# A change to a kernel

A Trainium2 kernel in raw Bass. Each change is traced through the code before it is run; then its result is given, and at the end why.

## The inputs

From the reference program:

~~~python
D_MODEL = 1024
BATCH = 1
SEQ = 256
DEPTH = 2
HEAD_DIM = 64
ROT_DIM = HEAD_DIM // 4
ROPE_THETA = 500000.0
NORM_EPS = 1e-6
Q_BLOCK = 128
D_FF = 2816
NEG_INF = -1e30
A_GROUPS = 4
A_CHUNK = 128
A_WIDTH = A_GROUPS * HEAD_DIM
B_HEADS = 12
B_KV_HEADS = 3
B_WIDTH = B_HEADS * HEAD_DIM
B_KV_WIDTH = B_KV_HEADS * HEAD_DIM
CMP_LEN = 32
CMP_STRIDE = 16
CMP_HIDDEN = 256
SLC_BLOCK = 64
SLC_TOPN = 8
WINDOW = 512
N_BRANCH = 3
FORCE_SCORE = 1e4
C_HEADS = 8
C_WIDTH = C_HEADS * HEAD_DIM
IDX_HEADS = 4
IDX_DIM = 32
IDX_ROT = IDX_DIM // 4
DSA_TOPK = 256
D_HEADS = 8
D_WIDTH = D_HEADS * HEAD_DIM
MOBA_BLOCK = 256
MOBA_TOPK = 3
EVEN_SPLITS = (2 * A_WIDTH, B_WIDTH) + (B_KV_WIDTH,) * 6 + (B_HEADS * N_BRANCH,)
ODD_SPLITS = (C_WIDTH, HEAD_DIM, HEAD_DIM, IDX_HEADS * IDX_DIM, IDX_DIM, IDX_HEADS, D_WIDTH, D_WIDTH, D_WIDTH)
EVEN_IN = sum(EVEN_SPLITS)
ODD_IN = sum(ODD_SPLITS)
MIX_OUT = A_WIDTH + B_WIDTH
N_EVEN = (DEPTH + 1) // 2
N_ODD = DEPTH // 2
DEPTH_2 = 1
def setup_inputs(seed=0):
    out = dict(first_inputs(seed))
    for name, value in second_inputs(seed + 1).items():
        if name != "x":
            out[name + "_2"] = value
    return out
def setup_inputs(seed=0):
    import zlib
    import numpy as np
    out = dict(_drawn_inputs(seed))
    spreads = {}
    factors = {'ev_cmp_pos_k': 4.312,
     'g_mix_2': 3.409,
     'w1_2': 3.445,
     'w2_2': 3.109,
     'a0_2': 3.999,
     'k_k_2': 62.1,
     'k_a_2': 2.902,
     'lnx_g_2': 58.16,
     'lnx_b_2': 40.218,
     'b_rgate_2': 34.49,
     'b_igate_2': 18.587,
     'g_ffn_2': 2.749,
     'b_rg_2': 6.04,
     'b_re_2': 27.786,
     'g_final_2': 28.014,
     'conv_b_2': 7.695,
     'b_ada_f_2': 3.105}
    for name, (base, spread) in spreads.items():
        noise = np.random.default_rng([zlib.crc32(name.encode()), seed]).standard_normal(out[name].shape)
        drawn = base * np.exp(spread * noise) if base else spread * noise
        out[name] = jnp.asarray(drawn.astype(out[name].dtype))
    for name, factor in factors.items():
        out[name] = (out[name] * factor).astype(out[name].dtype)
    return out
~~~

## The kernel

This version passes the check below. Parts that the changes do not touch are left out, as marked.

~~~python
from contextlib import ExitStack
import numpy as np
import concourse.bass as bass
from concourse import mybir
ALU = mybir.AluOpType
ACT = mybir.ActivationFunctionType
F32 = mybir.dt.float32
F32R = mybir.dt.float32r
I32 = mybir.dt.int32
U32 = mybir.dt.uint32
AX = mybir.AxisListType
P = 128
T = 256
D = 1024
NEG = -1e30
RING = 4
SLOT = 2048
SPLIT_TAGS = {a + b for a in ("f1_0", "f2_0", "f1_1", "f2_1", "moe") for b in "gud"} | {"evin", "odin", "win2"}
NAR = 30400
SRING = 5
UNITS = {"ffn": 11, "moe": 32}
def slot_order():
    o = []
    def units(tag, n):
        for u in range(n):
            o.extend([(tag + "g", u), (tag + "u", u), (tag + "d", u)])
    units("f1_0", 11)
    o.extend([("evin", g, a) for g in range(5) for a in range(2)])
    o.extend([("cmpk", 0), ("cmpk", 1), ("cmpv", 0), ("cmpv", 1)])
    o.extend([("evout", g) for g in range(4)])
    units("f2_0", 11)
    units("f1_1", 11)
    o.extend([("odin", g, a) for g in range(5) for a in range(2)])
    o.extend([("odout", g) for g in range(4)])
    units("f2_1", 11)
    o.extend([("ada", g) for g in range(32)])
    o.extend([("win2", g) for g in range(18)])
    o.extend([("pb", g) for g in range(2)] + [("pa", g) for g in range(2)])
    o.extend([("wout2", g) for g in range(4)])
    units("moe", 32)
    return o
COLS = [
# ... lines 43 to 50 left out
CONSTS = [
# ... lines 52 to 54 left out
def offsets(spec):
    at, out = 0, {}
    for n, w in spec:
        out[n] = (at, w)
        at += w
    return out, at
COFF, NCOL = offsets(COLS)
KOFF, NCON = offsets(CONSTS)
def const_array():
    a = np.zeros((P, NCON), np.float32)
    def put(n, v):
        o, w = KOFF[n]
        a[:v.shape[0], o:o + w] = v.reshape(v.shape[0], w)
# ... lines 68 to 93 left out
    def __init__(self, sem=None, val=None):
        self.sem, self.val, self.used = sem, val, False
class Prog:
    ENG = ("pe", "act", "dve", "pool", "sp")
    def __init__(self, nc, ctx):
        self.nc = nc
        self.q = {e: [] for e in self.ENG}
        self.sem = {e: ctx.enter_context(nc.semaphore("s_" + e)) for e in self.ENG}
        self.last = {e: None for e in self.ENG}
    def op(self, e, fn, after=(), chain=None):
        t = Tok(self.sem[e])
        after = [a for a in flat(after) if a is not None]
        if (chain if chain is not None else e in ("act", "dve", "pool")) and self.last[e] is not None:
            after.append(self.last[e])
        for a in after:
            a.used = True
        self.q[e].append((fn, after, t, 1))
        if fn is not None:
            self.last[e] = t
        return t
    def dma(self, e, fn, sem, val, after=()):
        t = Tok(sem, val)
        after = [a for a in flat(after) if a is not None]
        for a in after:
            a.used = True
        self.q[e].append((fn, after, t, 16))
        return t
# ... lines 121 to 143 left out
def flat(x):
    if x is None or isinstance(x, Tok):
        return [x] if x is not None else []
    out = []
    for y in x:
        out += flat(y)
    return out
def build(nc, W, S, K, XI, POS, OUT):
    with ExitStack() as ctx:
        def sb(name, shape, dt=F32):
            return ctx.enter_context(nc.sbuf_tensor(name, shape, dt))
# ... lines 155 to 158 left out
        cols = sb("cols", [P, NCOL])
        cons = sb("cons", [P, NCON])
        XT = sb("XT", [P, 8, T])
        SQ = sb("SQ", [P, 8, T])
        RS = sb("RS", [P, T])
        pos = sb("pos", [P, 2], I32)
        small = sb("small", [P, 512])
        with ExitStack() as c2:
            AR = c2.enter_context(nc.sbuf_tensor("AR", [P, NAR], F32))
        with ExitStack() as c2:
            HH = c2.enter_context(nc.sbuf_tensor("HH", [P, 8, T], F32R))
            HL = c2.enter_context(nc.sbuf_tensor("HL", [P, 8, T], F32R))
            AH = c2.enter_context(nc.sbuf_tensor("AH", [P, 4, T], F32R))
            AL = c2.enter_context(nc.sbuf_tensor("AL", [P, 4, T], F32R))
            AF = c2.enter_context(nc.sbuf_tensor("AF", [P, 4, T], F32))
            WGAP = c2.enter_context(nc.sbuf_tensor("WGAP", [P, NAR - 7168 - SRING * 4096], F32))
            WH = c2.enter_context(nc.sbuf_tensor("WH", [P, SRING, SLOT], F32R))
            WL = c2.enter_context(nc.sbuf_tensor("WL", [P, SRING, SLOT], F32R))
        ps = ctx.enter_context(nc.psum_tensor("ps", [P, 8, 512], F32))
        wsem = [ctx.enter_context(nc.semaphore(f"w{i}")) for i in range(RING)]
        isem = [ctx.enter_context(nc.semaphore(f"i{i}")) for i in range(5)]
        osem = ctx.enter_context(nc.semaphore("o"))
        def C(n, a=None, b=None):
            o, w = COFF[n]
            a, b = (0, w) if a is None else (a, b)
            return cols[:, o + a:o + b]
        def KC(n, a=None, b=None):
            o, w = KOFF[n]
            a, b = (0, w) if a is None else (a, b)
            return cons[:, o + a:o + b]
        ident = KC("ident")
        t_x = g.dma("act", lambda e: e.dma_start(XT[:, :, :], XI), isem[0], 16)
        t_k = g.dma("act", lambda e: e.dma_start(cons[:, :], K), isem[1], 16)
        t_c = g.dma("act", lambda e: e.dma_start(cols[:, :], S), isem[2], 16)
# ... lines 193 to 197 left out
        def load(after=()):
            n = st["load"]
            if n >= len(order):
                return
            st["load"] += 1
            freed[n] = g.dma("sp", lambda e, n=n: e.dma_start(ring[:, n % RING, :], W[n]),
                             wsem[n % RING], 16 * (n // RING + 1), after)
        for _ in range(RING):
            load()
        def take(key):
            n = st["take"]
            assert order[n] == key, (order[n], key)
            st["take"] += 1
            s = Slot()
            s.t, s.n = freed[n], n
            s.ap = ring[:, n % RING, :]
            return s
        read = {}
        def done(s, tok):
            read[s.n] = tok
            while st["load"] < len(order) and st["load"] - RING in read:
                load([read[st["load"] - RING]])
# ... lines 220 to 233 left out
        guard = [None]
        def split_upto():
            while sp_st["n"] < min(len(order_split), sp_st["on"]):
                n = sp_st["n"]
                if rprev[n] is not None and rprev[n] not in sread:
                    return
                i = order_split[n]
                if i != st["take"] or i not in freed:
                    return
                s = take(order[i])
                r = rpos[n]
                prev = sread.get(rprev[n])
                hs = []
                for q in range(4):
                    c = slice(q * 512, q * 512 + 512)
                    a = op("act", lambda e, c=c, r=r, s=s: e.activation(WH[:, r, c], s.ap[:, c], ACT.Copy), [s.t, prev, guard], chain=False)
                    b = op("dve", lambda e, c=c, r=r, s=s: e.tensor_tensor(WL[:, r, c], s.ap[:, c], WH[:, r, c].bitcast(F32), ALU.subtract),
                           [s.t, prev, guard, a], chain=False)
                done(s, b)
                stok[n] = b
                sp_st["n"] += 1
        class Pair:
            def __init__(self, h, l, n=None, t=None):
                self.h, self.l, self.n, self.t = h, l, n, t
            def view(self, f):
                return Pair(f(self.h), f(self.l), self.n, self.t)
        def enable(n_tags):
            sp_st["on"] = max([spos[i] for i in order_split if order[i][0] in n_tags]) + 1
            split_upto()
        def wtake(key):
            n = ssl.setdefault("n", 0)
            ssl["n"] = n + 1
            assert order[order_split[n]] == key, (key, order[order_split[n]])
            split_upto()
            r = rpos[n]
            return Pair(WH[:, r, :], WL[:, r, :], n, stok[n])
        def wdone(p, tok):
            sread[p.n] = tok
            split_upto()
        def mm3(out, A, B, start, stop, after=(), skip=False):
            op("pe", lambda e: e.matmul(out, A.h, B.h, start=start, stop=False, skip_group_check=skip), after)
            op("pe", lambda e: e.matmul(out, A.h, B.l, start=False, stop=False, skip_group_check=skip))
            return op("pe", lambda e: e.matmul(out, A.l, B.h, start=False, stop=stop, skip_group_check=skip))
        def mm(out, lhsT, rhs, start, stop, after=(), skip=False, tr=False):
            if tr:
                return op("pe", lambda e: e.transpose(out, lhsT, rhs), after)
            return op("pe", lambda e: e.matmul(out, lhsT, rhs, start=start, stop=stop, skip_group_check=skip), after)
        def tt(e, out, a, b, o, after=(), chain=None):
            return op(e, lambda q: q.tensor_tensor(out, a, b, o), after, chain)
        def ts(e, out, a, s1, s2, o0, o1=None, after=(), chain=None):
            if o1 is None:
                return op(e, lambda q: q.tensor_scalar(out, a, s1, None, o0), after, chain)
            return op(e, lambda q: q.tensor_scalar(out, a, s1, s2, o0, o1), after, chain)
        def rsq(out, a, after=(), pw=-0.5):
            x = act(out, a, ACT.Sqrt, [after, g.last["dve"]])
            if pw < 0:
                return op("dve", lambda q: q.reciprocal(out, out), [x])
            op("dve", None, [x], chain=False)
            return x
        def stt(out, a, s, b, o0, o1, after=(), chain=None):
            return op("dve", lambda q: q.scalar_tensor_tensor(out=out, in0=a, scalar=s, in1=b, op0=o0, op1=o1), after, chain)
        def act(out, a, f, after=(), chain=None, **kw):
            return op("act", lambda q: q.activation(out, a, f, **kw), after, chain)
        def cp(e, out, a, after=(), chain=None):
            if e == "act":
                return act(out, a, ACT.Copy, after, chain)
            return op(e, lambda q: q.tensor_copy(out, a), after, chain)
        bank = {i: [] for i in range(8)}
        def norm(gain, xtoks, eps, shift=None, gaintok=(), out=SQ, bk=7, outfree=(), split=True):
            tk = []
            for i in range(4):
                tk.append(act(SQ[:, 2 * i:2 * i + 2, :], XT[:, 2 * i:2 * i + 2, :], ACT.Square, [xtoks, t_k]))
            for k in range(8):
                m = mm(ps[:, bk, 0:T], KC("ones"), SQ[:, k, :], k == 0, k == 7, [tk[k // 2], bank[bk] if k == 0 else ()])
            a = ts("dve", RS[:, :], ps[:, bk, 0:T], 1.0 / D, eps, ALU.mult, ALU.add, [m])
            bank[bk] = [a]
            rsq(RS[:, :], RS[:, :], pw=-0.5)
            r = []
            for k in range(0, 8, 2):
                for kk in (k, k + 1):
                    x = stt(out[:, kk, :], XT[:, kk, :], gain[:, kk:kk + 1], RS[:, :], ALU.mult, ALU.mult, [t_c, gaintok, outfree], chain=kk == 0)
                    if shift is not None:
                        x = ts("dve", out[:, kk, :], out[:, kk, :], shift[:, kk:kk + 1], None, ALU.add, after=[gaintok, x], chain=False)
                if split:
                    y = cp("act", HH[:, k:k + 2, :], out[:, k:k + 2, :], [x, guard], chain=False)
                    z = tt("dve", HL[:, k:k + 2, :], out[:, k:k + 2, :], HH[:, k:k + 2, :].bitcast(F32), ALU.subtract, [y, guard], chain=False)
                    r += [(x, z)] * 2
                else:
                    r += [x] * 2
            return r
        HP = [Pair(HH[:, k, :], HL[:, k, :]) for k in range(8)]
        def units(tag, n, ht, scale_unit=None):
            firstw = [list(bank[b]) for b in range(4)]
            nb = 4 if scale_unit is None else 3
            used = {}
            readd = {}
            def down(u, j, wd, tok, last):
                m = None
                for d in range(8):
                    first = u == 0 and j == 0 and d % 2 == 0
                    m = mm3(ps[:, d // 2, (d % 2) * T:(d % 2) * T + T], wd.view(lambda w: w[:, j * 1024 + d * 128:j * 1024 + (d + 1) * 128]),
                            Pair(AH[:, (2 * u + j) % 4, :], AL[:, (2 * u + j) % 4, :]), first, last,
                            [wd.t, tok, firstw[d // 2] if first else ()], skip=True)
                readd[2 * u + j] = m
                if j == 1:
                    wdone(wd, m)
                return m
            pend = None
            wds = {}
            for u in range(n):
                wg, wu = wtake((tag + "g", u)), wtake((tag + "u", u))
                if scale_unit is not None and u == 0:
                    nextcw = scale_unit(0)
                for j in range(2):
                    i = 2 * u + j
                    b = 4 + i % nb
                    for k in range(8):
                        mm3(ps[:, b, 0:T], wg.view(lambda w: w[:, k * 256 + j * 128:k * 256 + j * 128 + 128]), HP[k], k == 0, k == 7,
                            [wg.t, ht[k], bank[b] if k == 0 else ()])
                    for k in range(8):
                        mu = mm3(ps[:, b, T:2 * T], wu.view(lambda w: w[:, k * 256 + j * 128:k * 256 + j * 128 + 128]), HP[k], k == 0, k == 7, [wu.t])
                    if j == 1:
                        wdone(wg, mu)
                        wdone(wu, mu)
                    si = i % 4
                    a = act(AF[:, si, :], ps[:, b, 0:T], ACT.Silu, [mu, used.get(i - 4), guard], chain=False)
                    x = tt("dve", AF[:, si, :], AF[:, si, :], ps[:, b, T:2 * T], ALU.mult, [a, mu], chain=False)
                    bank[b] = [x]
                    if scale_unit is not None:
                        x = tt("dve", AF[:, si, :], AF[:, si, :], nextcw[0], ALU.mult, [x, nextcw[1]], chain=False)
                        bank[7] = [x]
                    y = cp("act", AH[:, si, :], AF[:, si, :], [x, readd.get(i - 4)], chain=False)
                    z = tt("dve", AL[:, si, :], AF[:, si, :], AH[:, si, :].bitcast(F32), ALU.subtract, [y, readd.get(i - 4)], chain=False)
                    used[i] = z
                    if pend is not None:
                        m = down(*pend, False)
                    if scale_unit is not None and j == 1 and u + 1 < n:
                        nextcw = scale_unit(u + 1)
                    if j == 0:
                        wds[u] = wtake((tag + "d", u))
                    pend = (u, j, wds[u], z)
            return down(*pend, True)
        def ffn(tag, gain, xtoks):
            ht = norm(gain, xtoks, 1e-6)
            m = units(tag, 11, ht)
            r = []
            for b in range(4):
                xv = XT[:, 2 * b:2 * b + 2, :].rearrange("p a t -> p (a t)")
                x = stt(xv, ps[:, b, :], 0.5, xv, ALU.mult, ALU.add, [m], chain=False)
                bank[b] = [x]
                r.append(x)
            return r
        def proj_tok(tag, ncol, Z, ht, free=()):
            r = []
            for gi in range(5):
# ... lines 389 to 405 left out
        def proj_out(tag, O, otoks, xin):
            OT = SQ
            tks = {}
            for n in range(4):
                b = n
                for q in range(4):
                    th, k = divmod(4 * n + q, 8)
                    m = mm(ps[:, b, q * 128:(q + 1) * 128], O[:, th, k * 128:(k + 1) * 128], ident, 1, 1,
                           [otoks, bank[b] if q == 0 else ()], tr=True)
                th, k0 = divmod(4 * n, 8)
                x = cp("act" if n % 2 else "dve", OT[:, k0:k0 + 4, th * 128:(th + 1) * 128],
                       ps[:, b, :].rearrange("p (k t) -> p k t", k=4), [m], chain=False)
                bank[b] = [x]
                tks[n] = x
            r = []
            for gi in range(4):
                s = take((tag, gi))
                w = s.ap.rearrange("p (k n) -> p k n", k=8)
                b = 4 + gi
                for j in range(2):
                    for k in range(8):
                        m = mm(ps[:, b, j * T:(j + 1) * T], w[:, k, j * 128:(j + 1) * 128], OT[:, k, :], k == 0, k == 7,
                               [s.t, list(tks.values()), bank[b] if k == 0 and j == 0 else ()])
                done(s, m)
                xv = XT[:, 2 * gi:2 * gi + 2, :].rearrange("p a t -> p (a t)")
                x = tt("dve", xv, ps[:, b, :], xv, ALU.add, [m], chain=False)
                bank[b] = [x]
                r.append(x)
            return r
        posf = small[:, 0:2]
        ang = small[:, 16:32]
        kk_ = small[:, 32:48]
# ... lines 438 to 440 left out
        for th in range(2):
            ts("dve", ang[:, th * 8:(th + 1) * 8], KC("inv"), posf[:, th:th + 1], None, ALU.mult, after=[t_k])
        MAGIC = 12582912.0
# ... lines 444 to 451 left out
        PI = 3.1415925
# ... lines 453 to 475 left out
        def ev():
            evn[0] += 1
            return "act" if evn[0] % 2 else "dve"
        def headT(Z, c0, nh, dst, after, banks, hd=64):
# ... lines 480 to 492 left out
        def attention(items, SB, PT, stats, maskof, finish):
            n = len(items)
            stage = {}
            def s_stage(i):
                br, th, heads, qT, kT, V, deps = items[i]
                nk = 128 * (th + 1)
                b0 = 2 * (i % 2)
                sview = ps[:, b0:b0 + 2, :].rearrange("p b n -> p (b n)")[:, 0:4 * nk]
                for q, h in enumerate(heads):
                    for kb in range(th + 1):
                        m = mm(sview[:, q * nk + kb * 128:q * nk + kb * 128 + 128], qT(h)[:, th, :], kT(h)[:, kb, :], True, True,
                               [deps, bank[b0] if q == 0 else (), bank[b0 + 1] if q == 0 else ()])
                sbv = SB[:, i % 2, 0:4 * nk].rearrange("p (h k) -> p h k", h=4)
                mk, mt = maskof(br, th)
                mk = mk.unsqueeze(1).broadcast_to([P, 4, nk])
                x = stt(sbv, sview.rearrange("p (h k) -> p h k", h=4), 0.125, mk, ALU.mult, ALU.add,
                        [m, mt, stage.get(("pt", i - 2))])
                bank[b0] = bank[b0 + 1] = [x]
                mx = stats[:, i, 0:4]
                op("dve", lambda e: e.tensor_reduce(mx, sbv, AX.X, ALU.max))
                y = ts("dve", mx, mx, -1.0, None, ALU.mult)
                for q in range(4):
                    z = act(sbv[:, q, :], sbv[:, q, :], ACT.Exp, [y], chain=False, bias=stats[:, i, q:q + 1],
                            accum_out=stats[:, i, 4 + q:5 + q])
                w = op("dve", lambda e: e.reciprocal(stats[:, i, 8:12], stats[:, i, 4:8]), [z])
                stage[("e", i)] = z
                stage[("r", i)] = w
            def o_stage(i):
                br, th, heads, qT, kT, V, deps = items[i]
                nk = 128 * (th + 1)
                sbv = SB[:, i % 2, 0:4 * nk].rearrange("p (h k) -> p h k", h=4)
                ob = 6 + i % 2
                blk = [(q, kb) for q in range(4) for kb in range(th + 1)]
                ptk = []
                for c in range(0, len(blk), 4):
                    b = 4 + (c // 4)
                    for w, (q, kb) in enumerate(blk[c:c + 4]):
                        m = mm(ps[:, b, w * 128:(w + 1) * 128], sbv[:, q, kb * 128:(kb + 1) * 128], ident, 1, 1,
                               [stage[("e", i)], bank[b] if w == 0 else ()], tr=True)
                    x = cp("act" if c else "dve", PT[:, i % 2, c * 128:c * 128 + 512], ps[:, b, :], [m, stage.get(("o", i - 2))], chain=False)
                    bank[b] = [x]
                    ptk.append(x)
                stage[("pt", i)] = m
                for q, h in enumerate(heads):
                    for kb in range(th + 1):
                        w = blk.index((q, kb))
                        m = mm(ps[:, ob, q * 64:(q + 1) * 64], PT[:, i % 2, w * 128:(w + 1) * 128], V(h, kb),
                               kb == 0, kb == th, [ptk, bank[ob] if q == 0 and kb == 0 else ()])
                stage[("o", i)] = m
                x = finish(i, items[i], ps[:, ob, 0:256].rearrange("p (h d) -> p h d", h=4), stats[:, i, 8:12], [m, stage[("r", i)]])
                bank[ob] = [x]
                return x
            s_stage(0)
            for i in range(n):
                if i + 1 < n:
                    s_stage(i + 1)
                last = o_stage(i)
            return last
        def carve(*segs):
            segs = [list(x) for x in segs]
            def get(n):
                for sg_ in segs:
                    if sg_[1] - sg_[0] >= n:
                        sg_[0] += n
                        return AR[:, sg_[0] - n:sg_[0]]
                raise AssertionError((n, segs))
            return get
        RB = NAR - SRING * 4096
        enable({"f1_0d", "evin"})
        xt = ffn("f1_0", C("n1_0"), [t_x])
        ht = norm(C("nm_0"), xt, 1e-6)
        get = carve((4096, RB))
        Z = get(2 * 2468).rearrange("p (a n) -> p a n", a=2)
        get = carve((0, 2048), (RB, NAR), (2048, 4096))
        O = get(2 * 1024).rearrange("p (a n) -> p a n", a=2)
        zt = proj_tok("evin", 2468, Z, ht)
        QN = get(3072)[0:64, :].rearrange("p (a h t) -> p a h t", a=2, h=12)
# ... lines 570 to 590 left out
        blk = get(2 * 16 * 45).rearrange("p (w l h n) -> p w l h n", w=2, l=16, h=3)
# ... lines 592 to 618 left out
        KCT = get(48)[0:64, 0:45]
# ... lines 620 to 622 left out
        bank[4] = [tkc]
# ... lines 624 to 628 left out
        VB = get(3 * 256).rearrange("p (g r d) -> p g r d", g=3, r=4)
        op("dve", lambda e: e.memset(VB, 0.0))
        for gi in range(3):
# ... lines 632 to 634 left out
        for gi in range(3):
            for r in range(4):
                tvb = cp("dve", VB[32 * r:32 * r + 32, gi, r, :], ps[32 * r:32 * r + 32, 5, gi * 64:(gi + 1) * 64], [m])
        bank[5] = [tvb]
        tmp = get(2 * 576)
        trq = rope(Z, 512, 18, 64, 8, tmp, [zt_all, tqn])
        QT = get(3072)[0:64, :].rearrange("p (a h t) -> p a h t", a=2, h=12)
        KT = get(2 * 3 * 2 * 128)[0:64, :].rearrange("p (a h t) -> p a h t", a=2, h=6)
        tq = headT(Z, 512, 12, QT, trq, [0, 1])
        tk = headT(Z, 1280, 6, KT, trq, [2, 3])
# ... lines 645 to 701 left out
        SB = SQ[:, :, :].rearrange("p (a b) t -> p a (b t)", a=2)
        PT = get(2048).rearrange("p (a n) -> p a n", a=2)
        stats = small[:, 200:344].rearrange("p (i n) -> p i n", n=12)
        otmp = get(256).rearrange("p (h d) -> p h d", h=4)
        items = []
        for br in range(2):
# ... lines 708 to 714 left out
        def fin_even(i, item, o, r, after):
            br, th, heads = item[0], item[1], item[2]
            tt("dve", r, r, gv[:, th, heads[0]:heads[0] + 4, 1 + br], ALU.mult, after)
            y = tt("dve", otmp, o, r.unsqueeze(2).broadcast_to([P, 4, 64]), ALU.mult)
            z = Ob[:, th, heads[0]:heads[0] + 4, :]
            fin_last[0] = tt("dve", z, z, otmp, ALU.add)
            return y
# ... lines 722 to 725 left out
        xt = proj_out("evout", O, [fin_last[0]], xt)
        enable({"f1_1d", "odin"})
        xt = ffn("f2_0", C("n2_0"), xt)
        xt = ffn("f1_1", C("n1_1"), xt)
        ht = norm(C("nm_1"), xt, 1e-6)
        get = carve((4096, RB))
        Z = get(2 * 2340).rearrange("p (a n) -> p a n", a=2)
        get = carve((0, 2048), (RB, NAR), (2048, 4096))
        O = get(2 * 1024).rearrange("p (a n) -> p a n", a=2)
# ... lines 735 to 739 left out
        IT = get(2 * 5 * 128)[0:32, :].rearrange("p (a h t) -> p a h t", a=2, h=5)
        ti = headT(Z, 2176, 5, IT, r1, [0, 1], hd=32)
        QT = get(2 * 17 * 128)[0:64, :].rearrange("p (a h t) -> p a h t", a=2, h=17)
        tq = headT(Z, 0, 17, QT, r2, [2, 3])
        KT = get(2 * 8 * 128)[0:64, :].rearrange("p (a h t) -> p a h t", a=2, h=8)
        tk = headT(Z, 1088, 8, KT, r2, [4, 5])
        wi = small[:, 104:112].rearrange("p (a h) -> p a h", a=2)
        twi = ts("dve", wi, Z[:, :, 2336:2340], 0.5, None, ALU.mult)
        MS = get(384)
# ... lines 749 to 752 left out
        for th in range(2):
# ... lines 754 to 774 left out
        SB = SQ[:, :, :].rearrange("p (a b) t -> p a (b t)", a=2)
        PT = get(2048).rearrange("p (a n) -> p a n", a=2)
        items = []
        for br in (1, 0):
# ... lines 779 to 788 left out
        def fin_odd(i, item, o, r, after):
            br, th, heads = item[0], item[1], item[2]
            h0 = heads[0] + 8 * br
            fin_last[0] = tt("dve", Oh[:, th, h0:h0 + 4, :], o, r.unsqueeze(2).broadcast_to([P, 4, 64]), ALU.mult, after)
            return fin_last[0]
        attention(items, SB, PT, stats,
                  lambda br, th: (KC("madd%d" % th), t_k) if br else ((MS[:, 0:128] if th == 0 else MS[:, 128:384]), mtok), fin_odd)
        guard[0] = [fin_last[0], g.last["pe"], g.last["act"], g.last["dve"]]
        enable({"f2_1d"})
        xt = proj_out("odout", O, [fin_last[0]], xt)
        xt = ffn("f2_1", C("n2_1"), xt)
        xt = norm(C("nf"), xt, 1e-6, out=XT, split=False)
        MOD = small[:, 344:408]
        cs = small[:, 408:416]
        t0 = act(cs, C("c"), ACT.Silu, [t_c])
        for gi in range(32):
            s = take(("ada", gi))
            w = s.ap.rearrange("p (k n) -> p k n", k=8)
            for j in range(2):
                for k in range(8):
                    m = mm(ps[:, 6, 2 * gi + j:2 * gi + j + 1], w[:, k, j * 128:(j + 1) * 128], cs[:, k:k + 1], k == 0, k == 7,
                           [s.t, t0, bank[6] if gi == 0 and j == 0 and k == 0 else ()])
            done(s, m)
        tmod = tt("dve", MOD, ps[:, 6, 0:64], C("b_ada"), ALU.add, [m])
        bank[6] = [tmod]
        gm = small[:, 416:440]
        for n, (gn, o) in enumerate((("g_mix", 8), ("g_ffn", 32), ("g_final", 56))):
            tgm = stt(gm[:, 8 * n:8 * n + 8], MOD[:, o:o + 8], 1.0, C(gn), ALU.add, ALU.mult)
        ht = norm(gm[:, 0:8], xt, 1e-6, shift=MOD[:, 0:8], gaintok=[tgm, tmod])
        enable({"win2"})
        get = carve((4096, RB + 4096))
        RKV = get(12 * T).rearrange("p (c t) -> p c t", c=12)
        XG = get(8 * T + 12)
        XB = XG[:, 0:4 * (T + 3)].rearrange("p (c t) -> p c t", c=4)
        GB = XG[:, 4 * (T + 3):8 * T + 12].rearrange("p (c t) -> p c t", c=4)
        SG = get(16 * T).rearrange("p (c t) -> p c t", c=16)
        tz = op("pool", lambda e: e.memset(XB[:, :, 0:3], 0.0), [xt])
        pj = []
        for gi in range(18):
# ... lines 828 to 843 left out
                x = act(SG[:, c - 20:c - 18, :], pv, ACT.Sigmoid, [m], chain=False)
            bank[b] = [x]
            pj.append(x)
        get = carve((0, 4096), (RB + 4096 - 692, NAR))
        MG = get(2048).rearrange("p (c t) -> p c t", c=8)
        XX = get(2048).rearrange("p (i t) -> p i t", i=16)
        DX = AR[:, NAR - 2048:NAR].rearrange("p (c t) -> p c t", c=8)
# ... lines 851 to 854 left out
        LW = get(4 * T).rearrange("p (c t) -> p c t", c=4)
        AI = get(4 * T).rearrange("p (c t) -> p c t", c=4)
        GG_ = get(4 * T).rearrange("p (c t) -> p c t", c=4)
# ... lines 858 to 887 left out
        DX = SQ
# ... lines 889 to 905 left out
        XC = get(4 * T).rearrange("p (c t) -> p c t", c=4)
# ... lines 907 to 910 left out
        GR, GI = xm[:, 0:4, :], xm[:, 4:8, :]
# ... lines 912 to 923 left out
        A_, U_ = XB[:, :, 0:T], RKV
        B_ = DX[:, 0:4, :]
# ... lines 926 to 935 left out
        YB = GB
        tyb = tt("dve", YB, XC, GB, ALU.mult)
        def proj_p(tag, Y, ytok, half, acc, b0):
            for gi in range(2):
                s = take((tag, gi))
# ... lines 941 to 961 left out
        for q in range(3):
            X = RKV[:, 4 * q:4 * q + 4, :]
# ... lines 964 to 976 left out
        bank[4] = bank[5] = [x]
# ... lines 978 to 986 left out
        BN = XC
        x = tt("dve", BN, pv, Vr, ALU.mult, [m])
        bank[4] = bank[5] = [x]
        ts("dve", LW, LW, -float(np.exp(-0.5)), None, ALU.mult, after=[outs[0]])
        CU = DX[:, 0:4, :]
# ... lines 992 to 994 left out
        PP = xm[:, 4:8, :]
# ... lines 996 to 1003 left out
        BT = AI
# ... lines 1005 to 1011 left out
        TM = {}
# ... lines 1013 to 1027 left out
        SA = d4.rearrange("p c t -> p (c t)").rearrange("p (j h v) -> p j h v", j=2, h=8)
        UT = Rr.rearrange("p c t -> p (c t)").rearrange("p (q c v) -> p q c v", q=4, c=4)
        GM = get(16 * 512).rearrange("p (i n) -> p i n", i=16)
# ... lines 1031 to 1043 left out
        TN = XG[:, 0:2048].rearrange("p (i t) -> p i t", i=16)
# ... lines 1045 to 1090 left out
        AV = TN[:, 0:8, :].rearrange("p n t -> p (n t)").rearrange("p (i v) -> p i v", i=16)
# ... lines 1092 to 1099 left out
        WT = XX[:, 0:8, :].rearrange("p (c j) t -> p c j t", c=4)
# ... lines 1101 to 1158 left out
        Y = RKV[:, 0:4, :]
# ... lines 1160 to 1162 left out
        Y2 = RKV[:, 4:8, :]
        def headsum(src, after, b0=4):
            for c in range(4):
                m = mm(ps[:, b0 + c // 2, (c % 2) * T:(c % 2) * T + T], KC("bones"), src[:, c, :], True, True, [after, bank[b0 + c // 2] if c % 2 == 0 else ()])
            return m
        m = headsum(Y, [x])
        x = stt(Y, pv, -1.0 / 64, Y, ALU.mult, ALU.add, [m])
        bank[4] = bank[5] = [x]
# ... lines 1171 to 1173 left out
        bank[4] = bank[5] = [x]
# ... lines 1175 to 1184 left out
        for gi in range(4):
# ... lines 1186 to 1198 left out
        xt = r
        ht = norm(gm[:, 8:16], xt, 1e-6, shift=MOD[:, 24:32], gaintok=[tgm], outfree=[m])
        get = carve((7168, RB))
        LG = get(2 * 36).rearrange("p (a n) -> p a n", a=2)
        for th in range(2):
# ... lines 1204 to 1207 left out
        bank[4] = bank[5] = [x]
# ... lines 1209 to 1221 left out
        for gi in range(1, 4):
# ... lines 1223 to 1226 left out
        EW = get(80).rearrange("p (a n) -> p a n", a=2)
        op("dve", lambda e: e.memset(EW, -3e38))
        EL = EW[:, :, 0:32].rearrange("p a (g e) -> p a g e", g=4)
# ... lines 1230 to 1248 left out
        for a in range(2):
            m = mm(ps[0:32, 6, a * 128:(a + 1) * 128], ELf[:, a, :], ident, 1, 1, [x, bank[6] if a == 0 else ()], tr=True)
        CW = get(T)
        tcw = cp("dve", CW[0:32, :], ps[0:32, 6, 0:T], [m])
        bank[6] = [tcw]
        def scale_unit(u):
            o = 0
            m = mm(ps[:, 7, o:o + T], ident[0:32, u:u + 1].broadcast_to([32, 128]), CW[0:32, :], True, True,
                   [tcw, bank[7]])
            return ps[:, 7, o:o + T], m
        m = units("moe", 32, ht, scale_unit)
        r = []
        for c in range(8):
            x = stt(XT[:, c, :], ps[:, c // 2, (c % 2) * T:(c % 2) * T + T], MOD[:, 40 + c:41 + c], XT[:, c, :], ALU.mult, ALU.add, [m], chain=False)
            r.append(x)
            bank[c // 2] = [x]
        ht = norm(gm[:, 16:24], r, 1e-6, shift=MOD[:, 48:56], gaintok=[tgm], outfree=[m], split=False)
        for n in range(4):
            to = g.dma("sp", lambda e, n=n: e.dma_start(OUT[:, 2 * n:2 * n + 2, :], SQ[:, 2 * n:2 * n + 2, :]), osem, 16 * (n + 1), [ht[2 * n + 1]])
        op("sp", lambda e: e.wait_ge(osem, 64) and None, [])
        assert st["take"] == len(order)
        block = ctx.enter_context(nc.Block())
        g.emit(block)
def pack_weights(i):
    def units(tag, wg, wu, wd):
        n = wd.shape[0] // 256 if wd.ndim == 2 else wd.shape[0]
        for u in range(n):
            if wd.ndim == 2:
                gg, uu, dd = wg[:, 256 * u:256 * u + 256], wu[:, 256 * u:256 * u + 256], wd[256 * u:256 * u + 256]
            else:
                gg, uu, dd = wg[u], wu[u], wd[u]
            out[(tag + "g", u)] = kcols(gg)
            out[(tag + "u", u)] = kcols(uu)
            out[(tag + "d", u)] = kcols(dd)
    def kcols(w):
        k = w.shape[0] // 128
        return w.reshape(k, 128, w.shape[1]).transpose(1, 0, 2).reshape(128, -1)
# ... lines 1286 to 1302 left out
        for gi in range(5):
# ... lines 1304 to 1310 left out
        for gi in range(m.shape[1] // 256):
            out[(tag, gi)] = kcols(m[:, 256 * gi:256 * gi + 256])
    for tag, m in (("pa", i["p_a_2"][0]), ("pb", i["p_b_2"][0])):
        for gi in range(2):
# ... lines 1315 to 1317 left out
    W = np.empty((len(order), P, SLOT), np.float32)
# ... lines 1319 to 1323 left out
    def put(n, v):
        o, w = COFF[n]
        a[:v.shape[0], o:o + w] = v.reshape(v.shape[0], w)
    def col(v):
        return v.reshape(-1, P).T
# ... lines 1329 to 1366 left out
def kernel(**inputs):
# ... lines 1368 to 1376 left out
    args = [nc.dram_tensor(n, a.shape, mybir.dt.from_np(a.dtype), kind="ExternalInput").ap() for n, a in arrays.items()]
    out = nc.dram_tensor("out_0", (P, 8, T), F32, kind="ExternalOutput").ap()
# ... lines 1379 to 1383 left out
~~~

## The check

Each version is built for the chip and then run in the instruction-level simulator with its race detector on. The run must end, and the outputs must be finite and agree with the reference within bounds. A version can fail by a data race, a semaphore race, a deadlock, NaN or inf, wrong values, a read of memory that it has not written, or a refusal by the build. The simulator fills memory that was never written with NaN and refuses most reads of bytes that still belong to an earlier tile. The race detector takes semaphore waits and drains, with what follows from them, as order. Queue order serves between TensorE's matmuls and transposes, except in the row-tile case below; on another engine it does not order a compute instruction's write after an earlier compute instruction's read, whatever the distance. It also counts as data races, when nothing orders them, two engines on one PSUM bank and 32-partition quadrant, reads included; two matmuls from different row tiles of one tiling mode into one bank and quadrant; and two Pool instructions in which different Q7 cores both read or both write the same 16 partitions, the cores being counted from each operand's start partition. A wait on an engine's compute instruction covers its earlier compute instructions. Most reads of SBUF or PSUM bytes last written under another tensor's name are refused, padding included.

## Change 1, to the kernel above

~~~diff
--- before.py
+++ after.py
@@ -15,15 +15,20 @@
 NEG = -1e30
 RING = 4
 SLOT = 2048
+ADA_IN = ("f2_0", "f1_1", "f2_1")
 SPLIT_TAGS = {a + b for a in ("f1_0", "f2_0", "f1_1", "f2_1", "moe") for b in "gud"} | {"evin", "odin", "win2"}
-NAR = 30400
+NAR = 30000
 SRING = 5
 UNITS = {"ffn": 11, "moe": 32}
 def slot_order():
     o = []
+    ada = [0]
     def units(tag, n):
         for u in range(n):
             o.extend([(tag + "g", u), (tag + "u", u), (tag + "d", u)])
+            if tag in ADA_IN and ada[0] < 32:
+                o.append(("ada", ada[0]))
+                ada[0] += 1
     units("f1_0", 11)
     o.extend([("evin", g, a) for g in range(5) for a in range(2)])
     o.extend([("cmpk", 0), ("cmpk", 1), ("cmpv", 0), ("cmpv", 1)])
@@ -33,7 +38,7 @@
     o.extend([("odin", g, a) for g in range(5) for a in range(2)])
     o.extend([("odout", g) for g in range(4)])
     units("f2_1", 11)
-    o.extend([("ada", g) for g in range(32)])
+    assert ada[0] == 32
     o.extend([("win2", g) for g in range(18)])
     o.extend([("pb", g) for g in range(2)] + [("pa", g) for g in range(2)])
     o.extend([("wout2", g) for g in range(4)])
@@ -298,16 +303,41 @@
             if e == "act":
                 return act(out, a, ACT.Copy, after, chain)
             return op(e, lambda q: q.tensor_copy(out, a), after, chain)
+        MOD = small[:, 344:408]
+        warm = small[:, 488:489]
+        cs = small[:, 408:416]
+        acc = sb("acc", [P, 2, 256])
+        t_cs = act(cs, C("c"), ACT.Silu, [t_c])
+        ada_free = {}
+        def ada_sum(gi):
+            s = take(("ada", gi))
+            w = s.ap.rearrange("p (k n) -> p k n", k=8)
+            a = acc[:, gi % 2, :]
+            x = ts("dve", a, w[:, 0, :], cs[:, 0:1], None, ALU.mult, after=[s.t, t_cs, ada_free.get(gi - 2)], chain=False)
+            for k in range(1, 8):
+                x = stt(a, w[:, k, :], cs[:, k:k + 1], a, ALU.mult, ALU.add, [x], chain=False)
+            done(s, x)
+            return x
+        def ada_out(gi, x):
+            for j in range(2):
+                m = mm(ps[:, 7, j:j + 1], acc[:, gi % 2, j * 128:(j + 1) * 128], KC("ones", 0, 1), True, True, [x, bank[7]])
+            ada_free[gi] = m
+            y = tt("dve", MOD[:, 2 * gi:2 * gi + 2], ps[:, 7, 0:2], C("b_ada", 2 * gi, 2 * gi + 2), ALU.add, [m], chain=False)
+            bank[7] = [y]
+            return y
         bank = {i: [] for i in range(8)}
-        def norm(gain, xtoks, eps, shift=None, gaintok=(), out=SQ, bk=7, outfree=(), split=True):
+        def norm(gain, xtoks, eps, shift=None, gaintok=(), out=SQ, bk=7, outfree=(), split=True, nextf=ACT.Silu):
             tk = []
             for i in range(4):
-                tk.append(act(SQ[:, 2 * i:2 * i + 2, :], XT[:, 2 * i:2 * i + 2, :], ACT.Square, [xtoks, t_k]))
+                xd = xtoks[len(xtoks) // 4 * (i + 1) - 1] if len(xtoks) >= 4 else xtoks
+                tk.append(act(SQ[:, 2 * i:2 * i + 2, :], XT[:, 2 * i:2 * i + 2, :], ACT.Square, [xd, t_k], chain=i == 0))
+            act(warm, KC("ones", 0, 1), ACT.Sqrt, chain=False)
             for k in range(8):
                 m = mm(ps[:, bk, 0:T], KC("ones"), SQ[:, k, :], k == 0, k == 7, [tk[k // 2], bank[bk] if k == 0 else ()])
             a = ts("dve", RS[:, :], ps[:, bk, 0:T], 1.0 / D, eps, ALU.mult, ALU.add, [m])
             bank[bk] = [a]
             rsq(RS[:, :], RS[:, :], pw=-0.5)
+            act(warm, KC("ones", 0, 1), nextf, chain=False)
             r = []
             for k in range(0, 8, 2):
                 for kk in (k, k + 1):
@@ -322,22 +352,25 @@
                     r += [x] * 2
             return r
         HP = [Pair(HH[:, k, :], HL[:, k, :]) for k in range(8)]
+        adan, ada_x, t_mod = [0], [None], [None]
         def units(tag, n, ht, scale_unit=None):
             firstw = [list(bank[b]) for b in range(4)]
-            nb = 4 if scale_unit is None else 3
+            nb = 3 if scale_unit is None else 2
             used = {}
             readd = {}
             def down(u, j, wd, tok, last):
-                m = None
+                per = {}
                 for d in range(8):
                     first = u == 0 and j == 0 and d % 2 == 0
                     m = mm3(ps[:, d // 2, (d % 2) * T:(d % 2) * T + T], wd.view(lambda w: w[:, j * 1024 + d * 128:j * 1024 + (d + 1) * 128]),
                             Pair(AH[:, (2 * u + j) % 4, :], AL[:, (2 * u + j) % 4, :]), first, last,
                             [wd.t, tok, firstw[d // 2] if first else ()], skip=True)
+                    if d % 2:
+                        per[d // 2] = m
                 readd[2 * u + j] = m
                 if j == 1:
                     wdone(wd, m)
-                return m
+                return per
             pend = None
             wds = {}
             for u in range(n):
@@ -361,7 +394,7 @@
                     bank[b] = [x]
                     if scale_unit is not None:
                         x = tt("dve", AF[:, si, :], AF[:, si, :], nextcw[0], ALU.mult, [x, nextcw[1]], chain=False)
-                        bank[7] = [x]
+                        bank[6 + u % 2] = [x]
                     y = cp("act", AH[:, si, :], AF[:, si, :], [x, readd.get(i - 4)], chain=False)
                     z = tt("dve", AL[:, si, :], AF[:, si, :], AH[:, si, :].bitcast(F32), ALU.subtract, [y, readd.get(i - 4)], chain=False)
                     used[i] = z
@@ -371,7 +404,17 @@
                         nextcw = scale_unit(u + 1)
                     if j == 0:
                         wds[u] = wtake((tag + "d", u))
+                        if ada_x[0] is not None:
+                            t_mod[0] = ada_out(*ada_x[0])
+                            ada_x[0] = None
+                    elif tag in ADA_IN and adan[0] < 32:
+                        ada_x[0] = (adan[0], ada_sum(adan[0]))
+                        adan[0] += 1
+                        split_upto()
                     pend = (u, j, wds[u], z)
+            if ada_x[0] is not None:
+                t_mod[0] = ada_out(*ada_x[0])
+                ada_x[0] = None
             return down(*pend, True)
         def ffn(tag, gain, xtoks):
             ht = norm(gain, xtoks, 1e-6)
@@ -379,7 +422,7 @@
             r = []
             for b in range(4):
                 xv = XT[:, 2 * b:2 * b + 2, :].rearrange("p a t -> p (a t)")
-                x = stt(xv, ps[:, b, :], 0.5, xv, ALU.mult, ALU.add, [m], chain=False)
+                x = stt(xv, ps[:, b, :], 0.5, xv, ALU.mult, ALU.add, [m[b]], chain=False)
                 bank[b] = [x]
                 r.append(x)
             return r
@@ -499,9 +542,8 @@
                 b0 = 2 * (i % 2)
                 sview = ps[:, b0:b0 + 2, :].rearrange("p b n -> p (b n)")[:, 0:4 * nk]
                 for q, h in enumerate(heads):
-                    for kb in range(th + 1):
-                        m = mm(sview[:, q * nk + kb * 128:q * nk + kb * 128 + 128], qT(h)[:, th, :], kT(h)[:, kb, :], True, True,
-                               [deps, bank[b0] if q == 0 else (), bank[b0 + 1] if q == 0 else ()])
+                    m = mm(sview[:, q * nk:(q + 1) * nk], qT(h)[:, th, :], kT(h)[:, 0:th + 1, :], True, True,
+                           [deps, bank[b0] if q == 0 else (), bank[b0 + 1] if q == 0 else ()])
                 sbv = SB[:, i % 2, 0:4 * nk].rearrange("p (h k) -> p h k", h=4)
                 mk, mt = maskof(br, th)
                 mk = mk.unsqueeze(1).broadcast_to([P, 4, nk])
@@ -511,17 +553,15 @@
                 mx = stats[:, i, 0:4]
                 op("dve", lambda e: e.tensor_reduce(mx, sbv, AX.X, ALU.max))
                 y = ts("dve", mx, mx, -1.0, None, ALU.mult)
+                yield
                 for q in range(4):
                     z = act(sbv[:, q, :], sbv[:, q, :], ACT.Exp, [y], chain=False, bias=stats[:, i, q:q + 1],
                             accum_out=stats[:, i, 4 + q:5 + q])
-                w = op("dve", lambda e: e.reciprocal(stats[:, i, 8:12], stats[:, i, 4:8]), [z])
                 stage[("e", i)] = z
-                stage[("r", i)] = w
-            def o_stage(i):
+            def t_stage(i):
                 br, th, heads, qT, kT, V, deps = items[i]
                 nk = 128 * (th + 1)
                 sbv = SB[:, i % 2, 0:4 * nk].rearrange("p (h k) -> p h k", h=4)
-                ob = 6 + i % 2
                 blk = [(q, kb) for q in range(4) for kb in range(th + 1)]
                 ptk = []
                 for c in range(0, len(blk), 4):
@@ -529,24 +569,34 @@
                     for w, (q, kb) in enumerate(blk[c:c + 4]):
                         m = mm(ps[:, b, w * 128:(w + 1) * 128], sbv[:, q, kb * 128:(kb + 1) * 128], ident, 1, 1,
                                [stage[("e", i)], bank[b] if w == 0 else ()], tr=True)
-                    x = cp("act" if c else "dve", PT[:, i % 2, c * 128:c * 128 + 512], ps[:, b, :], [m, stage.get(("o", i - 2))], chain=False)
+                    x = cp("dve" if c else "act", PT[:, i % 2, c * 128:c * 128 + 512], ps[:, b, :], [m, stage.get(("o", i - 2))], chain=False)
                     bank[b] = [x]
                     ptk.append(x)
                 stage[("pt", i)] = m
+                stage[("pe", i)] = ptk
+            def o_stage(i):
+                br, th, heads, qT, kT, V, deps = items[i]
+                ob = 6 + i % 2
+                ptk = stage[("pe", i)]
+                blk = [(q, kb) for q in range(4) for kb in range(th + 1)]
                 for q, h in enumerate(heads):
                     for kb in range(th + 1):
                         w = blk.index((q, kb))
                         m = mm(ps[:, ob, q * 64:(q + 1) * 64], PT[:, i % 2, w * 128:(w + 1) * 128], V(h, kb),
                                kb == 0, kb == th, [ptk, bank[ob] if q == 0 and kb == 0 else ()])
                 stage[("o", i)] = m
-                x = finish(i, items[i], ps[:, ob, 0:256].rearrange("p (h d) -> p h d", h=4), stats[:, i, 8:12], [m, stage[("r", i)]])
+                w = op("dve", lambda e: e.reciprocal(stats[:, i, 8:12], stats[:, i, 4:8]), [stage[("e", i)]])
+                x = finish(i, items[i], ps[:, ob, 0:256].rearrange("p (h d) -> p h d", h=4), stats[:, i, 8:12], [m, w])
                 bank[ob] = [x]
                 return x
-            s_stage(0)
-            for i in range(n):
-                if i + 1 < n:
-                    s_stage(i + 1)
-                last = o_stage(i)
+            for i in range(-1, n + 1):
+                sg_ = s_stage(i + 1) if i + 1 < n else iter(())
+                next(sg_, None)
+                if 0 <= i < n:
+                    t_stage(i)
+                next(sg_, None)
+                if i >= 1:
+                    last = o_stage(i - 1)
             return last
         def carve(*segs):
             segs = [list(x) for x in segs]
@@ -798,23 +848,10 @@
         xt = proj_out("odout", O, [fin_last[0]], xt)
         xt = ffn("f2_1", C("n2_1"), xt)
         xt = norm(C("nf"), xt, 1e-6, out=XT, split=False)
-        MOD = small[:, 344:408]
-        cs = small[:, 408:416]
-        t0 = act(cs, C("c"), ACT.Silu, [t_c])
-        for gi in range(32):
-            s = take(("ada", gi))
-            w = s.ap.rearrange("p (k n) -> p k n", k=8)
-            for j in range(2):
-                for k in range(8):
-                    m = mm(ps[:, 6, 2 * gi + j:2 * gi + j + 1], w[:, k, j * 128:(j + 1) * 128], cs[:, k:k + 1], k == 0, k == 7,
-                           [s.t, t0, bank[6] if gi == 0 and j == 0 and k == 0 else ()])
-            done(s, m)
-        tmod = tt("dve", MOD, ps[:, 6, 0:64], C("b_ada"), ALU.add, [m])
-        bank[6] = [tmod]
         gm = small[:, 416:440]
         for n, (gn, o) in enumerate((("g_mix", 8), ("g_ffn", 32), ("g_final", 56))):
-            tgm = stt(gm[:, 8 * n:8 * n + 8], MOD[:, o:o + 8], 1.0, C(gn), ALU.add, ALU.mult)
-        ht = norm(gm[:, 0:8], xt, 1e-6, shift=MOD[:, 0:8], gaintok=[tgm, tmod])
+            tgm = stt(gm[:, 8 * n:8 * n + 8], MOD[:, o:o + 8], 1.0, C(gn), ALU.add, ALU.mult, [t_mod[0]])
+        ht = norm(gm[:, 0:8], xt, 1e-6, shift=MOD[:, 0:8], gaintok=[tgm, t_mod[0]])
         enable({"win2"})
         get = carve((4096, RB + 4096))
         RKV = get(12 * T).rearrange("p (c t) -> p c t", c=12)
@@ -1252,17 +1289,17 @@
         tcw = cp("dve", CW[0:32, :], ps[0:32, 6, 0:T], [m])
         bank[6] = [tcw]
         def scale_unit(u):
-            o = 0
-            m = mm(ps[:, 7, o:o + T], ident[0:32, u:u + 1].broadcast_to([32, 128]), CW[0:32, :], True, True,
-                   [tcw, bank[7]])
-            return ps[:, 7, o:o + T], m
+            b = 6 + u % 2
+            m = mm(ps[:, b, 0:T], ident[0:32, u:u + 1].broadcast_to([32, 128]), CW[0:32, :], True, True,
+                   [tcw, bank[b]])
+            return ps[:, b, 0:T], m
         m = units("moe", 32, ht, scale_unit)
         r = []
         for c in range(8):
-            x = stt(XT[:, c, :], ps[:, c // 2, (c % 2) * T:(c % 2) * T + T], MOD[:, 40 + c:41 + c], XT[:, c, :], ALU.mult, ALU.add, [m], chain=False)
+            x = stt(XT[:, c, :], ps[:, c // 2, (c % 2) * T:(c % 2) * T + T], MOD[:, 40 + c:41 + c], XT[:, c, :], ALU.mult, ALU.add, [m[c // 2]], chain=False)
             r.append(x)
             bank[c // 2] = [x]
-        ht = norm(gm[:, 16:24], r, 1e-6, shift=MOD[:, 48:56], gaintok=[tgm], outfree=[m], split=False)
+        ht = norm(gm[:, 16:24], r, 1e-6, shift=MOD[:, 48:56], gaintok=[tgm], split=False)
         for n in range(4):
             to = g.dma("sp", lambda e, n=n: e.dma_start(OUT[:, 2 * n:2 * n + 2, :], SQ[:, 2 * n:2 * n + 2, :]), osem, 16 * (n + 1), [ht[2 * n + 1]])
         op("sp", lambda e: e.wait_ge(osem, 64) and None, [])
~~~

### Trace

1. The diff, in order.
 - Constants and `slot_order`: `NAR` 30400 to 30000, and the 32 `ada` slots move to follow units of f2_0, f1_1 and f2_1.
 - New helpers: `MOD`, `warm`, `cs` in `small`; a new tensor `acc` of 2048 bytes per partition; `ada_sum` (DVE, ring slot to `acc`); `ada_out` (PE to bank 7, DVE to `MOD`).
 - `norm`: each Square waits on one quarter of `xtoks` and is chained only for i = 0; two `warm` activations are added.
 - `units`: banks 4 to 6, or 4 and 5 for moe; `down` returns a dict per bank; ada work is placed inside the loop.
 - `ffn` and the moe epilogue use `m[b]` and `m[c // 2]`.
 - `attention`: one matmul per head over both key blocks; the transposes become `t_stage`; the loop is skewed; the reciprocal moves.
 - Old ada block removed; `t_mod[0]` replaces `tmod`.
 - `scale_unit` alternates banks 6 and 7; the last norm loses `outfree=[m]`.

2. `slot_order` and ring. Units in the three tags: 11 + 11 + 11 = 33, so 32 ada slots are placed and the assert holds; the last unit of f2_1 gets none. Does `take(("ada", gi))` meet its slot? For unit u the order is g, u, d, ada. At j = 0 `wtake` takes d; at j = 1 `ada_sum` takes ada. Meanwhile `split_upto` stops at `if i != st["take"] or i not in freed: return`, because ada is no split slot, and the added `split_upto()` resumes after it. Keys agree for u = 0, 5 and 10.

3. Ada data. `ada_sum(0)` writes `acc[:, 0, :]` by a `tensor_scalar` waiting on `s.t` and `t_cs`, then seven `stt` each waiting on the one before. `ada_out` waits on `x` and `bank[7]`, reduces the partitions with a ones column, and evacuates. Reuse of `acc[:, 0]` at gi = 2 waits on `ada_free.get(0)`, the last matmul of gi = 0, and PE order covers j = 0. DVE may read PSUM, and `acc` is written before its read. Bank 7 is free of the gate matmuls, since `nb = 3` uses 4, 5, 6. All 32 pairs fill 64 columns of `MOD` before `gm`, which waits on `t_mod[0]`.

4. `norm` and its inputs. For the ffn token list of length 4, `xtoks[4 // 4 * (i + 1) - 1]` is token i, which writes `XT[:, 2i:2i+2]`. For length 8 it is 1, 3, 5, 7, and the even writer is earlier on DVE. So the reads of `XT` are covered.

5. Is the write side of the Squares covered as well? Each writes `SQ[:, 2 * i:2 * i + 2, :]`. Before, every Square waited on all of `xtoks`. The caller after `proj_out` deserves a trace, because there `OT = SQ` and the matmuls read `OT[:, k, :]` for all k in 0..7, for every gi in 0..3. The token r[0] comes from `x = tt("dve", xv, ps[:, b, :], xv, ALU.add, [m], chain=False)`, whose m is the last matmul of gi = 0. Groups gi = 1, 2, 3 still read `SQ[:, 0, :]` and `SQ[:, 1, :]` after that.

6. Odout case by hand. `enable({"f2_1d"})` comes before `proj_out`; it stops at once since the next slot to take is `odout`. Inside `proj_out` no split is called. Last ACT instruction: the `cp` for n = 3, which fills OT. Then `ffn("f2_1", ...)` calls `norm`. Square 0 waits on r[0], `t_k` and, by its chain, that `cp`. r[0] proves only gi = 0 of the PE stream done. The gi = 1 matmuls wait on `s.t`, their weights' load, and on tokens long past. Nothing makes Square 0 wait for them. So ACT writes `SQ[:, 0:2, :]` while PE has 16 matmuls each of gi = 1, 2, 3 that read all of SQ, four of each touching that slice.

7. Evout case: does something else supply the order? There `enable({"f1_1d", "odin"})` follows `proj_out` and may issue splits of f2_0 g0, u0, d0. Their ACT copies wait on loads that wait for `read` of evout slots 0, 1, 2, because `RING` is 4. Square 0, chained to the last copy, would then follow gi = 2 at best. Slot 3's matmuls, gi = 3, still read `SQ[:, 0:6, :]` with nothing before Squares 0 to 2; the next load, ada 0, is not waited on by ACT. Even with that help the order is missing. Later users cannot help: the ones matmuls follow the Squares. This is an unordered write after read across ACT and PE, on any schedule, since no wait exists; besides, the values can be spoiled.

8. Arena offsets. RB = 30000 - 20480 = 9520, formerly 9920. `WGAP` is 30000 - 7168 - 20480 = 2352. Z for evin: 4096 + 4936 = 9032, fits. Second part: RKV 4096..7168, XG to 9228, SG to 13324. The next carve starts at `RB + 4096 - 692` = 12924, where it was 13324, exactly SG's end. MG and XX fill 0..4096, so the next tensor carved lands at 12924 and covers the last 400 columns of SG. A reader of that part of SG after that tensor is written would get wrong numbers; the readers are in left-out lines, so the consequence is not settled. The segment's length, 17076, is unchanged, so no carve assertion there.

9. Space. `acc` adds 2048 bytes and the AR pair loses 1600: 448 more. Printed tensors with a 32768-byte ring give about 174 KB; cols and cons widths are left out, so no total can be formed.

10. Attention. `sview[:, q*nk:(q+1)*nk]` with nk = 256 puts two heads in a 512-column bank, so no output crosses a bank. Loop at i = -1: `s_stage(0)` first half then exps. At i = 0: scores of item 1, transposes of 0, exps of 1. At i = 1: scores of 2 wait on `("pt", 0)`, present; transposes of 1; then `o_stage(0)`. PT slot 0 is rewritten at i = 2 after `("o", 0)`, issued at i = 1. At i = n only `o_stage(n - 1)` runs. No cycle.

11. moe. Scale tiles alternate 6 and 7; gates use 4 and 5. `bank[6 + u % 2] = [x]` matches `b = 6 + u % 2`, and u + 2 waits on the j = 1 multiply of u. The per-bank token is the last odd d, whose PE predecessors include the even one. The dropped `outfree=[m]` guarded SQ, which the moe matmuls do not read.

12. Weighing. The build meets no printed refusal and the wait graph has no cycle. The SQ overlap is first met after evout, on ACT against PE, and is certain because no wait links Squares 0 to 2 with the remaining `proj_out` matmuls. The SG overlap comes later and rests on unseen readers. The forecast is that the race detector will report ACT's Square into SQ against the matmul reads of `OT`.

Verdict before the run: it fails with a data race (chance of passing: 4 in 100).

### Result

The version failed with a data race.

~~~text
RaceCondition: Single-core race (core 0)
WRITE(SQ) without proper synchronization with prior op READ(SQ) which is PE instruction #2293, but this WRITE is only synchronized with PE instructions through #2284.
Prior Instruction I-2468 :  PE Matmult out=[dt.float32@ps_set+3840:[[4096, 128], [1, 256]]] in=[dt.float32@SQ_set:[[2048, 128], [1, 256]], dt.float32@ring_set+4224:[[8192, 128], [1, 128]]] start_tensor_calc=True stop_tensor_calc=False tile_size=(128, 128) tile_position=(0, 0) 
Current Instruction I-15079 : ACT Activation wait:S[s_act]>=307 out=[dt.float32@SQ_set:[[2048, 128], [1, 512]]] in=[dt.float32@XT_set:[[2048, 128], [1, 512]], 0, 1, 0] func=ActivationFunctionType.Square  update:S[s_act]++1
~~~

## Trying a fix

Steps 5 to 7 found it: Square 0 of f2_0's `norm` (I-15079) lacks a wait on PE #2293, a gi = 3 `proj_out` matmul (bank 7, j = 1, k = 0); #2284 ends gi = 2. Step 8's SG overlap is mended too, with `acc` kept in `WGAP`.

~~~diff
--- before.py
+++ after.py
@@ -18,5 +18,5 @@
 ADA_IN = ("f2_0", "f1_1", "f2_1")
 SPLIT_TAGS = {a + b for a in ("f1_0", "f2_0", "f1_1", "f2_1", "moe") for b in "gud"} | {"evin", "odin", "win2"}
-NAR = 30000
+NAR = 30400
 SRING = 5
 UNITS = {"ffn": 11, "moe": 32}
@@ -307,5 +307,5 @@
         warm = small[:, 488:489]
         cs = small[:, 408:416]
-        acc = sb("acc", [P, 2, 256])
+        acc = WGAP[:, 2240:2752].rearrange("p (a n) -> p a n", a=2)
         t_cs = act(cs, C("c"), ACT.Silu, [t_c])
         ada_free = {}
@@ -475,5 +475,5 @@
                 bank[b] = [x]
                 r.append(x)
-            return r
+            return [(x, m) for x in r]
         posf = small[:, 0:2]
         ang = small[:, 16:32]
~~~

Each pair carries the last `proj_out` matmul, so all four Squares follow every read of `OT`; the list length stays 4. With 30400, the second part of that carve starts at SG's end, 13324, again. `acc` takes columns 9408 to 9920, above both Z tensors and below the ring, so no SBUF is added; SG overwrites it only after later PE work. The main risk is a hidden fault in left-out uses of `small` or in the moe part. Chance of passing: 80 in 100.

The patched version passed the check.

The run confirms that the added wait closes the reported race and that the whole patch passes; it was not run on a chip. The patch cures the SQ fault. Each Square after `proj_out` still waits on its own quarter's add, but none may now start before the last matmul there; the cut of `NAR` is given up as well. The `NAR` and `acc` hunks were not tested alone, and whether SG's readers come after the write of the tensor carved there is a guess at left-out lines.

## Why change 1 failed

The rule comes from the check: queue order does not order ACT against PE, so ACT's write must be ordered after PE's earlier reads of the same bytes by a wait or a drain, directly or through what follows from one. Before the change, `[xtoks, t_k]` included `r[3]`, whose `m` ends the last group; that protected the reads of `OT`.

The Trainium skill's overview calls unsynchronised concurrent access a real hazard. A chip could corrupt the projection, most plainly after odout, where no split copy delays Square 0 (not run).

The trace in hindsight. The forecast of the trace was right, and steps 5 to 7 decided it. Step 9's "448 more" is likely false: `acc` was allocated after both `c2` stacks closed, so it likely took freed arena bytes, leaving the total 1600 smaller. The trace thus missed a likely overlap of `acc` with `AR` or `HH` (not run alone). The patched version removes it by placing `acc` in `WGAP`, a part of the arena that the printed layout leaves free while `acc` is in use; the try did not name this overlap. Step 8's sums hold (12924 against 13324, 400 columns), but which tensor lands there rests on left-out lines. The patched version lacks that overlap, since `NAR` is 30400 again. The results settle the SQ doubt, not the SG one.

To carry over. When a wait on all producers is narrowed to one slice, list the readers of the buffer the instruction overwrites, since the dropped tokens may have been their only order. When a tensor is added, check whether it is allocated before or after a scoped arena closes.
